# A change to a kernel

A Trainium2 kernel in Tile. Each change is traced through the code before it is run; then its result is given, and at the end why.

## The inputs

From the reference program:

~~~python
D_MODEL = 1024
BATCH = 1
SEQ = 2048
DEPTH = 1
HEAD_DIM = 64
N_MIXERS = 4
GROUP_WIDTH = D_MODEL // N_MIXERS
GROUP_HEADS = GROUP_WIDTH // HEAD_DIM
CHUNK = 128
POOL_WINDOWS = (2, 4, 8, 16)
POOL_GROUPS = len(POOL_WINDOWS)
POOL_GROUP_DIM = GROUP_WIDTH // POOL_GROUPS
WINDOW = 128
SWA_Q_HEADS = GROUP_HEADS
SWA_KV_HEADS = 2
SWA_GROUP = SWA_Q_HEADS // SWA_KV_HEADS
SB_HEADS = GROUP_HEADS
SB_BLOCK = 128
N_BUCKETS = 32
MAX_DISTANCE = 128
D_FF = ((8 * D_MODEL // 3 + 255) // 256) * 256
EPS = 1e-6
IN_SIZES = (GROUP_WIDTH, GROUP_WIDTH, GROUP_WIDTH,
            GROUP_WIDTH, SWA_KV_HEADS * HEAD_DIM, SWA_KV_HEADS * HEAD_DIM,
            GROUP_WIDTH, GROUP_WIDTH, GROUP_WIDTH)
D_IN = sum(IN_SIZES)
kernel_name = "hybrid_parallel_headgroup_trunk"
_first_inputs = setup_inputs
_narrow_inputs = setup_inputs
~~~

The reference program's inputs, by name, type and shape:

~~~text
x: float32 [1, 2048, 1024]
w_in: float32 [1, 1024, 2048]
w_out: float32 [1, 1024, 1024]
sgu_w: float32 [1, 4, 128, 128]
sgu_b: float32 [1, 4, 128]
pool_w: float32 [1, 4, 64, 64]
pool_scale: float32 [1, 256]
swa_sinks: float32 [1, 4]
rel_bias: float32 [32, 4]
mix_out_gain: float32 [1, 1024]
norm_mix: float32 [1, 1024]
norm_ffn: float32 [1, 1024]
w_gate_up: float32 [1, 1024, 5632]
w_down: float32 [1, 2816, 1024]
norm_final: float32 [1024]
~~~

## The kernel

This version passes the check below. Parts that the changes do not touch are left out, as marked.

~~~python
import math
from contextlib import ExitStack
import numpy as np
import concourse.bass as bass
import concourse.tile as tile
from concourse import mybir
F32 = mybir.dt.float32
F32R = mybir.dt.float32r
AF = mybir.ActivationFunctionType
ALU = mybir.AluOpType
PSUM = bass.MemoryType.PSUM
P = 128
T = 2048
D = 1024
# ... lines 15 to 17 left out
HD = 64
CH = 512
NCH = T // CH
NB = T // P
SUB = 256
NS = T // SUB
# ... lines 24 to 31 left out
def _constants():
    c = {}
    c["ident"] = np.eye(P, dtype=np.float32)
    c["ones"] = np.ones((P, P), np.float32)
    c["stack"] = np.concatenate([np.eye(HD, dtype=np.float32)] * 2, 0)
# ... lines 37 to 40 left out
    oh = np.zeros((32, 384), np.float32)
    oh[b[inside], j[inside]] = 1.0
    c["onehot"] = oh
# ... lines 44 to 47 left out
    for g in range(4):
        rows = slice((g % 2) * HD, (g % 2) * HD + HD)
# ... lines 50 to 54 left out
def _layout(inputs):
# ... lines 56 to 61 left out
    def cols(*ranges):
        return np.concatenate([w[:, :, lo:lo + n] for lo, n in ranges], 2)
    cm = [cols((o, P)) for o in (D_K, D_Q, B_IN, B_IN + P, D_K + P, D_Q + P, C_K, C_Q, C_Q + P)]
    a["w_cm"] = np.stack(cm, 0)
    a["w_v"] = cols((D_V, 256), (C_V, P))
    a["w_a"] = cols((A_U, 512))
# ... lines 68 to 84 left out
def build(nc, tc, A, upto=9):
    with ExitStack() as top:
        _build(nc, tc, A, top, upto)
def _build(nc, tc, A, top, upto):
    V, S, G = nc.vector, nc.scalar, nc.gpsimd
    def load(out, in_):
        nc.sync.dma_start(out, in_)
    const = top.enter_context(tc.tile_pool(name="const", bufs=1))
    dram = top.enter_context(tc.tile_pool(name="dram", bufs=1, space=bass.MemoryType.DRAM))
    yd = [dram.tile([CH, D], F32, name=f"yd{c}") for c in range(NCH)]
    vd = [dram.tile([CH, 256], F32, name=f"vd{c}") for c in range(NCH)]
    x2d = [dram.tile([CH, D], F32, name=f"x2d{c}") for c in range(NCH)]
    biasd = dram.tile([4, P, 384], F32, name="biasd")
    ident = const.tile([P, P], F32, name="ident")
    load(ident, A["c_ident"])
    ones = const.tile([P, P], F32, name="ones")
    load(ones, A["c_ones"])
    mhalf = const.tile([P, 16], F32, name="mhalf")
    G.memset(mhalf, -0.5)
    gmix = const.tile([P, KT], F32, name="gmix")
    load(gmix, A["norm_mix"])
    rx = const.tile([P, NB], F32, name="rx")
    def rstd(out, ss, n, pool):
        k = ss.shape[-1]
        t = pool.tile([P, k], F32, name="rs_t", tag=f"rs{k}", bufs=2)
        V.tensor_scalar(t, ss, 1.0 / n, EPS, op0=ALU.mult, op1=ALU.add)
# ... lines 111 to 118 stand in the diff
        for t in tfix:
            G.memset(t[:, CH:CH + 1], 1.0)
# ... lines 121 to 127 stand in the diff
                for i in range(2):
                    b = 2 * s + i
                    xt = pp.tile([P, D], F32, name="xt", tag="raw")
# ... lines 131 to 137 stand in the diff
                nc.tensor.matmul(bc[:, i * P:(i + 1) * P], ones, dg, start=True, stop=True)
            rbc = pp.tile([P, SUB], F32, name="rbc")
            S.copy(rbc, bc[:, :SUB])
            out = []
            for q in range(2):
                xr = pp.tile([P, 4, SUB], F32, name="xr", tag="raw")
                load(xr, A["xT"][q * CH:(q + 1) * CH, tok].rearrange("(k p) t -> p k t", p=P))
# ... lines 145 to 151 stand in the diff
            return out
        def split_w(pp, src, n, name):
            w = pp.tile([P, 2, KT, n], F32R, name=name, bufs=1)
            per = min(KT, D // n) if D % n == 0 else 2
            for k in range(0, KT, per):
                raw = pp.tile([P, per, n], F32, name="wraw", tag="raw")
                load(raw, src[:, k:k + per])
                S.copy(w[:, 0, k:k + per], raw)
                G.tensor_tensor(w[:, 1, k:k + per], raw, w[:, 0, k:k + per].bitcast(F32), op=ALU.subtract)
            return w
        def proj_cm(h, w):
            ps = psum.tile([P, CH], F32, name="ps", tag="mm")
            o = ps[:, :SUB]
            for k in range(KT):
                hk = h[k // 4][:, k % 4]
                nc.tensor.matmul(o, w[:, 0, k], hk[:, 0], start=k == 0, stop=False)
                nc.tensor.matmul(o, w[:, 0, k], hk[:, 1], start=False, stop=False)
                nc.tensor.matmul(o, w[:, 1, k], hk[:, 0], start=False, stop=k == KT - 1)
            return o
        def proj_tm(h, w, n, i):
            ps = psum.tile([P, CH], F32, name="ps", tag="mm")
            o = ps[:, :n]
            t = slice(i * P, (i + 1) * P)
            for k in range(KT):
                hk = h[k // 4][:, k % 4, :, t]
                nc.tensor.matmul(o, hk[:, 0], w[:, 0, k], start=k == 0, stop=False)
                nc.tensor.matmul(o, hk[:, 0], w[:, 1, k], start=False, stop=False)
                nc.tensor.matmul(o, hk[:, 1], w[:, 0, k], start=False, stop=k == KT - 1)
            return o
        def dup_q(ps, outs, cols):
            for h in range(2):
                q = outs[h]
                r = slice(h * HD, h * HD + HD)
                o = slice((1 - h) * HD, (1 - h) * HD + HD)
                S.copy(q[r, 0, cols], ps[r])
                V.tensor_tensor(q[r, 1, cols], ps[r], q[r, 0, cols].bitcast(F32), op=ALU.subtract)
                S.copy(q[o, 0, cols], ps[r])
                V.tensor_tensor(q[o, 1, cols], ps[r], q[r, 0, cols].bitcast(F32), op=ALU.subtract)
        def stack_k(ps, outs):
            for h in range(2):
                r = slice(h * HD, h * HD + HD)
                o = slice((1 - h) * HD, (1 - h) * HD + HD)
                S.copy(outs[h][r], ps[r])
                V.tensor_tensor(outs[h][o], ps[r], outs[h][r].bitcast(F32), op=ALU.subtract)
        def put_v(b, src):
            src = src.rearrange("p (h d) -> p h d", h=2)
            S.copy(vstack[:, b, :, 0:HD], src)
# ... lines 199 to 257 stand in the diff
        def store_y(s, lo, hi, tile_):
            half = slice((s % 2) * SUB, (s % 2 + 1) * SUB)
            load(yd[s // 2][half, lo:hi].rearrange("(b p) d -> p b d", p=P), tile_)
        def mixer_c(pp):
            sinks = pp.tile([P, 4], F32, name="sinks", bufs=1)
            load(sinks, A["swa_sinks"].broadcast_to([P, 4]))
            bias = pp.tile([P, 4, 256], F32, name="bias", bufs=1)
# ... lines 265 to 297 stand in the diff
                        zv = z.rearrange("p (h k) -> p h k", h=2)
                        for hd in range(2):
                            for u in range(2):
                                nc.tensor.matmul(zv[:, hd, lo:], q[hd][:, u, i * P:(i + 1) * P],
                                                 ck[g][:, i * P + lo:i * P + 256], start=u == 0, stop=u == 1)
                        V.scalar_tensor_tensor(lg[:, i, 2 * g:2 * g + 2, lo:], zv[:, :, lo:], 0.125,
# ... lines 304 to 309 stand in the diff
                V.tensor_tensor(nm, nm, sk, op=ALU.max)
                es = pp.tile([P, 2, 4], F32, name="es", tag="es")
                V.tensor_tensor(es, sk, nm, op=ALU.subtract)
                V.tensor_scalar(nm, nm, -1.0, None, op0=ALU.mult)
                S.activation(es, es, AF.Exp)
                su = pp.tile([P, 2, 4], F32, name="su", tag="su")
                for i in range(2):
                    for hd in range(4):
                        S.activation(lg[:, i, hd, :], lg[:, i, hd, :], AF.Exp, bias=nm[:, i, hd:hd + 1],
                                     accum_out=su[:, i, hd:hd + 1])
                V.tensor_tensor(su, su, es, op=ALU.add)
                V.reciprocal(su, su)
                yc = pp.tile([P, 2, 4, HD], F32, name="yc", tag="yc")
                for i in range(2):
# ... lines 324 to 330 stand in the diff
                            nc.tensor.transpose(tr[:, u * P:(u + 1) * P], lg[:, i, hd, u * P:(u + 1) * P], ident)
                        et = pp.tile([P, 256], F32, name="et", tag="et", bufs=3)
# ... lines 333 to 340 stand in the diff
                store_y(s, 512, 768, yc.rearrange("p b h d -> p b (h d)"))
            make_bias()
            return swa
        def mixer_a(pp):
            sgw = pp.tile([P, 4, P], F32, name="sgw", bufs=1)
            load(sgw, A["sgu_wT"])
            G.affine_select(out=sgw, in_=sgw, pattern=[[0, 4], [1, P]], compare_op=ALU.is_ge, fill=0.0, base=0,
                            channel_multiplier=-1)
            sgb = pp.tile([P, 4], F32, name="sgb", bufs=1)
            load(sgb, A["sgu_bT"])
            def gelu(ps, out):
                xs = pp.tile([P, 512], F32, name="xs", tag="ga")
                S.copy(xs, ps)
                q = pp.tile([P, 512], F32, name="gq", tag="gb")
                G.tensor_tensor(q, xs, xs, op=ALU.mult)
                V.tensor_scalar(q, q, 0.044715, 1.0, op0=ALU.mult, op1=ALU.add)
                G.tensor_tensor(q, q, xs, op=ALU.mult)
                S.activation(q, q, AF.Sigmoid, scale=GELU_C)
                G.tensor_tensor(out, q, xs, op=ALU.mult)
            def sgu(s, h, w):
                u = pp.tile([P, 2, 256], F32, name="u", tag="u")
# ... lines 362 to 367 stand in the diff
                    gv = g[:, 256:].rearrange("p (h d) -> p h d", h=4)
                    mu = pp.tile([P, 4], F32, name="mu", tag="mu")
                    V.tensor_reduce(mu, gv, axis=mybir.AxisListType.X, op=ALU.add)
                    V.tensor_scalar(mu, mu, -1.0 / HD, None, op0=ALU.mult)
                    mb = mu.rearrange("p (h o) -> p h o", o=1).broadcast_to([P, 4, HD])
                    V.tensor_tensor(gv, gv, mb, op=ALU.add)
                    sq = pp.tile([P, 256], F32, name="sq", tag="sq")
                    G.tensor_tensor(sq, g[:, 256:], g[:, 256:], op=ALU.mult)
                    vs = pp.tile([P, 4], F32, name="vs", tag="vs")
                    V.tensor_reduce(vs, sq.rearrange("p (h d) -> p h d", h=4), axis=mybir.AxisListType.X, op=ALU.add)
                    rv = pp.tile([P, 4], F32, name="rv", tag="rv")
                    rstd(rv, vs, HD, pp)
                    rb = rv.rearrange("p (h o) -> p h o", o=1).broadcast_to([P, 4, HD])
# ... lines 381 to 387 stand in the diff
                store_y(s, 0, 256, u)
            return sgu
        def mixer_b(pp):
            poolw = pp.tile([P, 2, P], F32, name="poolw", bufs=1)
            V.memset(poolw, 0.0)
            for g in range(4):
                r = slice((g % 2) * HD, (g % 2) * HD + HD)
                load(poolw[r, g // 2, r], A["pool_w"][g])
            pscale = pp.tile([P, 256], F32, name="pscale", bufs=1)
            load(pscale, A["pool_scale"].broadcast_to([P, 256]))
            pinv = pp.tile([P, 2], F32, name="pinv", bufs=1)
            load(pinv, A["c_inv"])
            phead = pp.tile([P, 2, 16], F32, name="phead", bufs=1)
            load(phead, A["c_head"])
            hist = [pp.tile([P, 16], F32, name=f"hist{t}", bufs=1) for t in range(2)]
            for t in range(2):
                V.memset(hist[t], 0.0)
            def pool(s, h, ws):
                yb = pp.tile([P, 2, 256], F32, name="yb", tag="yb")
# ... lines 407 to 412 stand in the diff
                    if s < NS - 1:
                        V.tensor_copy(hist[t], xs[:, SUB:])
                    cur = xs
                    sums = []
                    for step in ([1, 2] if t == 0 else [1, 2, 4, 8]):
                        nx = pp.tile([P, W], F32, name="pnx", tag="pb", bufs=3)
                        lo = 2 * step - 1
                        V.tensor_tensor(nx[:, lo:], cur[:, lo:], cur[:, lo - step:W - step], op=ALU.add)
                        sums.append(nx)
                        cur = nx
                    pl = pp.tile([P, SUB], F32, name="pl", tag="pc", bufs=1)
                    for half, sm in ((0, sums[-2]), (1, sums[-1])):
                        r = slice(half * HD, half * HD + HD)
                        V.scalar_tensor_tensor(pl[r], sm[r, 16:], pinv[r, t:t + 1], xs[r, 16:],
                                               op0=ALU.mult, op1=ALU.subtract)
# ... lines 428 to 434 stand in the diff
                    sc = pscale[:, t * P:(t + 1) * P].rearrange("p (o d) -> p o d", o=1).broadcast_to([P, 2, P])
                    V.tensor_tensor(yb[:, :, t * P:(t + 1) * P], o[:, :SUB].rearrange("p (i d) -> p i d", i=2), sc,
# ... lines 437 to 515 stand in the diff
                load(y, yd[b // 4][(b % 4) * P:(b % 4 + 1) * P, :])
                xr = op.tile([P, D], F32, name="xres", tag="xres")
                load(xr, A["x"][rows, :])
                ss = op.tile([P, 4], F32, name="oss", tag="oss")
                for m in range(4):
                    junk = op.tile([P, 256], F32, name="ojunk", tag="ojunk", bufs=1)
                    S.activation(junk, y[:, m * 256:(m + 1) * 256], AF.Square, accum_out=ss[:, m:m + 1])
                r = op.tile([P, 4], F32, name="orr", tag="orr")
                rstd(r, ss, 256, op)
                for m in range(4):
                    V.tensor_scalar(y[:, m * 256:(m + 1) * 256], y[:, m * 256:(m + 1) * 256], r[:, m:m + 1], None,
                                    op0=ALU.mult)
                yT = op.tile([P, KT, 2, P], F32R, name="yT", tag="yT")
                for half in range(2):
                    tr = psum.tile([P, CH], F32, name="ytr", tag="tr")
                    for k in range(4):
                        kk = half * 4 + k
                        nc.tensor.transpose(tr[:, k * P:(k + 1) * P], y[:, kk * P:(kk + 1) * P], ident)
                    trv = tr.rearrange("p (k t) -> p k t", k=4)
                    ks = slice(half * 4, half * 4 + 4)
                    S.copy(yT[:, ks, 0, :], trv)
                    V.tensor_tensor(yT[:, ks, 1, :], trv, yT[:, ks, 0, :].bitcast(F32), op=ALU.subtract)
                for half in range(2):
                    cs = slice(half * CH, (half + 1) * CH)
                    ps = psum.tile([P, CH], F32, name="ops", tag="mm")
                    for k in range(KT):
                        nc.tensor.matmul(ps, yT[:, k, 0, :], wo[k][:, 0, cs], start=k == 0, stop=False)
# ... lines 543 to 549 stand in the diff
        gffn = fp.tile([P, D], F32, name="gffn", bufs=1)
        load(gffn, A["norm_ffn"].broadcast_to([P, D]))
        gfin = fp.tile([P, D], F32, name="gfin", bufs=1)
        load(gfin, A["norm_final"].broadcast_to([P, D]))
        TB = 1024
        NT = TB // P
        def fsplit(src, n=D):
            raw = fp.tile([P, n], F32, name="fraw", tag="fraw", bufs=3)
            load(raw, src)
            w = fp.tile([P, 2, n], F32R, name="fw", tag="fw", bufs=6)
            S.copy(w[:, 0], raw)
            G.tensor_tensor(w[:, 1], raw, w[:, 0].bitcast(F32), op=ALU.subtract)
            return w
        def rnorm(xa, g, out, junk):
            ss = fp.tile([P, 1], F32, name="fss", tag="fss")
            S.activation(junk, xa, AF.Square, accum_out=ss)
            r = fp.tile([P, 1], F32, name="fr", tag="fr")
            rstd(r, ss, D, fp)
            V.scalar_tensor_tensor(out, xa, r, g, op0=ALU.mult, op1=ALU.mult)
        for blk in range(T // TB):
            xa = []
            hT = fp.tile([P, KT, 2, TB], F32R, name="hT", tag="hT", bufs=1)
            for i in range(NT):
                b = blk * NT + i
                x = fp.tile([P, D], F32, name="xa", tag="xa", bufs=NT)
                load(x, x2d[b // 4][(b % 4) * P:(b % 4 + 1) * P, :])
                xa.append(x)
                h2 = fp.tile([P, D], F32, name="h2", tag="h2", bufs=1)
                rnorm(x, gffn, h2, h2)
                for half in range(2):
                    tr = psum.tile([P, CH], F32, name="htr", tag="dn")
                    for k in range(4):
                        kk = half * 4 + k
                        nc.tensor.transpose(tr[:, k * P:(k + 1) * P], h2[:, kk * P:(kk + 1) * P], ident)
                    trv = tr.rearrange("p (k t) -> p k t", k=4)
                    ks = slice(half * 4, half * 4 + 4)
                    t = slice(i * P, (i + 1) * P)
                    S.copy(hT[:, ks, 0, t], trv)
                    V.tensor_tensor(hT[:, ks, 1, t], trv, hT[:, ks, 0, t].bitcast(F32), op=ALU.subtract)
            acts = []
            for f in range(NF):
                pss = []
                for u in range(2):
                    w = fsplit(A["w_gu"][f, :, u].rearrange("p k m -> p (k m)"))
                    pair = [psum.tile([P, CH], F32, name="gu", tag=f"gu{u}") for _ in range(2)]
                    for k in range(KT):
                        sl = slice(k * P, (k + 1) * P)
# ... lines 597 to 600 left out
                    pss.append(pair)
                a = fp.tile([P, 2, TB], F32R, name="act", tag="act", bufs=3)
                for n in range(2):
                    cs = slice(n * CH, (n + 1) * CH)
                    sg = fp.tile([P, CH], F32, name="sg", tag="sg")
                    S.activation(sg, pss[0][n], AF.Sigmoid)
                    V.tensor_tensor(sg, pss[0][n], sg, op=ALU.mult)
                    V.tensor_tensor(sg, pss[1][n], sg, op=ALU.mult)
                    S.copy(a[:, 0, cs], sg)
                    V.tensor_tensor(a[:, 1, cs], sg, a[:, 0, cs].bitcast(F32), op=ALU.subtract)
                acts.append((a, fsplit(A["w_down"][f * P:(f + 1) * P, :])))
                if len(acts) == 2 or f == NF - 1:
                    for i in range(NT):
                        t = slice(i * P, (i + 1) * P)
                        for n in range(2):
                            cs = slice(n * CH, (n + 1) * CH)
                            ps = psum.tile([P, CH], F32, name="dn", tag="dn")
                            m = [(a[:, ai, t], w[:, wi, cs]) for a, w in acts for ai, wi in ((0, 0), (0, 1), (1, 0))]
                            for q, (l, rr) in enumerate(m):
                                nc.tensor.matmul(ps, l, rr, start=q == 0, stop=q == len(m) - 1)
                            V.tensor_tensor(xa[i][:, cs], ps, xa[i][:, cs], op=ALU.add)
                    acts = []
            for i in range(NT):
                o = fp.tile([P, D], F32, name="fo", tag="h2", bufs=1)
                rnorm(xa[i], gfin, o, o)
                load(A["out"][blk * TB + i * P:blk * TB + (i + 1) * P, :], o)
def kernel(**inputs):
    import concourse.bacc as bacc
    from concourse.bass_utils import run_bass_kernel_spmd
    arrays = _layout(inputs)
    nc = bacc.Bacc("TRN2", target_bir_lowering=False, num_devices=1)
    A = {n: nc.dram_tensor("in_" + n, v.shape, mybir.dt.from_np(v.dtype), kind="ExternalInput").ap()
         for n, v in arrays.items()}
    A["out"] = nc.dram_tensor("out_0", (T, D), F32, kind="ExternalOutput").ap()
    with tile.TileContext(nc) as tc:
        build(nc, tc, A)
    r = run_bass_kernel_spmd(nc, [{"in_" + n: v for n, v in arrays.items()}], core_ids=[0])
    return r.results[0]["out_0"].reshape(1, T, D)
~~~

## The check

Each version is built for the chip and then run in the instruction-level simulator with its race detector on. The run must end, and the outputs must be finite and agree with the reference within bounds. A version can fail by a data race, a semaphore race, a deadlock, NaN or inf, wrong values, a read of memory that it has not written, or a refusal by the build. The simulator fills memory that was never written with NaN and refuses most reads of bytes that still belong to an earlier tile. Tile gives a tile its slot at its first write; tiles of one tag take their slots in the order in which the code first writes them, while other ready work may be reordered; a deadlock over slots is found when the kernel is built.

## Change 1, to the kernel above

~~~diff
--- before.py
+++ after.py
@@ -111,8 +111,9 @@
         G.tensor_tensor(out, t, mhalf[:, :k], op=ALU.pow)
     with ExitStack() as ph1:
         psum = ph1.enter_context(tc.tile_pool(name="psum1", bufs=2, space=PSUM))
-        c1 = ph1.enter_context(tc.tile_pool(name="c1", bufs=1, side="left"))
-        sb = ph1.enter_context(tc.tile_pool(name="sb", bufs=2, side="left"))
+        ph1sb = ExitStack()
+        c1 = ph1sb.enter_context(tc.tile_pool(name="c1", bufs=1, side="left"))
+        sb = ph1sb.enter_context(tc.tile_pool(name="sb", bufs=2, side="left"))
         stack = c1.tile([P, HD], F32, name="stack")
         load(stack, A["c_stack"])
         tfix = [c1.tile([P, CH + 1], F32, name=f"tfix{i}") for i in range(3)]
@@ -121,7 +122,7 @@
         tcount = [0]
         kstack = [c1.tile([P, T], F32R, name=f"kstack{h}") for h in range(2)]
         vstack = c1.tile([P, NB, 2, P], F32R, name="vstack")
-        def make_h(s, pp, first):
+        def make_h(s, pp, first, hb=4):
             tok = slice(s * SUB, (s + 1) * SUB)
             if first:
                 ss = pp.tile([P, 2], F32, name="ss")
@@ -131,7 +132,7 @@
                     load(xt, A["x"][b * P:(b + 1) * P, :])
                     S.activation(xt, xt, AF.Square, accum_out=ss[:, i:i + 1])
                 rstd(rx[:, 2 * s:2 * s + 2], ss, D, pp)
-            bc = psum.tile([P, CH], F32, name="bc", tag="mm")
+            bc = psum.tile([P, CH], F32, name="bc", tag="ms", bufs=1)
             for i in range(2):
                 dg = pp.tile([P, P], F32, name="dg")
                 V.tensor_scalar(dg, ident, rx[:, 2 * s + i:2 * s + i + 1], None, op0=ALU.mult)
@@ -145,7 +146,7 @@
                 for k in range(4):
                     V.scalar_tensor_tensor(xr[:, k], xr[:, k], gmix[:, 4 * q + k:4 * q + k + 1], rbc,
                                            op0=ALU.mult, op1=ALU.mult)
-                h = pp.tile([P, 4, 2, SUB], F32R, name="h", tag="h", bufs=4)
+                h = pp.tile([P, 4, 2, SUB], F32R, name="h", tag="h", bufs=hb)
                 S.copy(h[:, :, 0], xr)
                 G.tensor_tensor(h[:, :, 1], xr, h[:, :, 0].bitcast(F32), op=ALU.subtract)
                 out.append(h)
@@ -199,59 +200,71 @@
             V.tensor_tensor(vstack[:, b, :, HD:P], src, vstack[:, b, :, 0:HD].bitcast(F32), op=ALU.subtract)
         def stick(c, pair, q):
             ysb = sb.tile([P, 4, 2, HD], F32, name="ysb", tag="ysb", bufs=1)
-            for h in range(2):
-                acc = psum.tile([P, CH], F32, name="acc", tag="acc")
-                carry = [1.0] * 4
-                first = True
-                for j in range(c, -1, -1):
-                    wq = []
-                    for i in range(4):
-                        n = P * (i + 1) if j == c else CH
-                        c0 = CH - n
-                        z = psum.tile([P, CH], F32, name="z", tag="z")
-                        qs = slice(i * P, (i + 1) * P)
-                        ks = kstack[h][:, j * CH:j * CH + n]
-                        nc.tensor.matmul(z[:, :n], q[h][:, 0, qs], ks, start=True, stop=False)
-                        nc.tensor.matmul(z[:, :n], q[h][:, 1, qs], ks, start=False, stop=True)
-                        t = tfix[tcount[0] % 3]
-                        tcount[0] += 1
-                        S.activation(t[:, c0:CH], z[:, :n], AF.Sigmoid, scale=-0.125)
-                        s = sb.tile([P, CH], F32, name="s", tag="s", bufs=6)
-                        S.activation(s[:, c0:CH], z[:, :n], AF.Sigmoid, scale=0.125)
-                        if j == c:
-                            for tl, fill in ((t, 1.0), (s, 0.0)):
-                                G.affine_select(out=tl[:, CH - P:CH], in_=tl[:, CH - P:CH], pattern=[[-1, P]],
-                                                compare_op=ALU.is_gt, fill=fill, base=0, channel_multiplier=1)
-                        pr = sb.tile([P, CH + 1], F32, name="pr", tag="pr", bufs=3)
-                        V.tensor_tensor_scan(pr[:, c0:][:, ::-1], t[:, c0:][:, ::-1], t[:, c0:][:, ::-1],
-                                             carry[i], op0=ALU.mult, op1=ALU.bypass)
-                        if j > 0:
-                            carry[i] = sb.tile([P, 1], F32, name="cr", tag="cr", bufs=12)
-                            G.tensor_copy(carry[i], pr[:, c0:c0 + 1])
-                        V.tensor_tensor(s[:, c0:], s[:, c0:], pr[:, c0 + 1:], op=ALU.mult)
-                        wq.append(s)
-                    for kb in range(4):
-                        lo = kb if j == c else 0
-                        tr = psum.tile([P, CH], F32, name="tr", tag="tr")
-                        for i in range(lo, 4):
-                            col = (3 - i + kb) * P if j == c else kb * P
-                            nc.tensor.transpose(tr[:, i * P:(i + 1) * P], wq[i][:, col:col + P], ident)
-                        wt = sb.tile([P, 2, CH], F32R, name="wt", tag="wt", bufs=2)
-                        r = slice(lo * P, CH)
-                        S.copy(wt[:, 0, r], tr[:, r])
-                        V.tensor_tensor(wt[:, 1, r], tr[:, r], wt[:, 0, r].bitcast(F32), op=ALU.subtract)
-                        vs = vstack[:, 4 * j + kb, h, :]
-                        nc.tensor.matmul(acc[:, r], vs, wt[:, 0, r], start=first, stop=False)
-                        last = j == 0 and kb == 3
-                        nc.tensor.matmul(acc[:, r], vs, wt[:, 1, r], start=False, stop=last)
-                        first = False
+            acc = [None, None]
+            carry = [[1.0] * 4 for _ in range(2)]
+            def weights(h, j, i, out):
+                n = P * (i + 1) if j == c else CH
+                c0 = CH - n
+                z = psum.tile([P, CH], F32, name="z", tag="z")
+                qs = slice(i * P, (i + 1) * P)
+                ks = kstack[h][:, j * CH:j * CH + n]
+                nc.tensor.matmul(z[:, :n], q[h][:, 0, qs], ks, start=True, stop=False)
+                nc.tensor.matmul(z[:, :n], q[h][:, 1, qs], ks, start=False, stop=True)
+                t = tfix[tcount[0] % 3]
+                tcount[0] += 1
+                S.activation(t[:, c0:CH], z[:, :n], AF.Sigmoid, scale=-0.125)
+                w = sb.tile([P, CH], F32, name="s", tag="s", bufs=8)
+                S.activation(w[:, c0:], z[:, :n], AF.Sigmoid, scale=0.125)
+                if j == c:
+                    for tl, fill in ((t, 1.0), (w, 0.0)):
+                        G.affine_select(out=tl[:, CH - P:CH], in_=tl[:, CH - P:CH], pattern=[[-1, P]],
+                                        compare_op=ALU.is_gt, fill=fill, base=0, channel_multiplier=1)
+                pr = sb.tile([P, CH + 1], F32, name="pr", tag="pr", bufs=3)
+                V.tensor_tensor_scan(pr[:, c0:][:, ::-1], t[:, c0:][:, ::-1], t[:, c0:][:, ::-1],
+                                     carry[h][i], op0=ALU.mult, op1=ALU.bypass)
+                if j > 0:
+                    carry[h][i] = sb.tile([P, 1], F32, name="cr", tag="cr", bufs=12)
+                    G.tensor_copy(carry[h][i], pr[:, c0:c0 + 1])
+                V.tensor_tensor(w[:, c0:], w[:, c0:], pr[:, c0 + 1:], op=ALU.mult)
+                out.append(w)
+            def values(h, j, kb, wq):
+                lo = kb if j == c else 0
+                r = slice(lo * P, CH)
+                tr = psum.tile([P, CH], F32, name="tr", tag="tr")
+                for i in range(lo, 4):
+                    col = (3 - i + kb) * P if j == c else kb * P
+                    nc.tensor.transpose(tr[:, i * P:(i + 1) * P], wq[i][:, col:col + P], ident)
+                wt = sb.tile([P, 2, CH], F32R, name="wt", tag="wt", bufs=2)
+                S.copy(wt[:, 0, r], tr[:, r])
+                V.tensor_tensor(wt[:, 1, r], tr[:, r], wt[:, 0, r].bitcast(F32), op=ALU.subtract)
+                vs = vstack[:, 4 * j + kb, h, :]
+                first = j == c and kb == 0
+                if first:
+                    acc[h] = psum.tile([P, CH], F32, name="acc", tag="acc", bufs=1)
+                nc.tensor.matmul(acc[h][:, r], vs, wt[:, 0, r], start=first, stop=False)
+                nc.tensor.matmul(acc[h][:, r], vs, wt[:, 1, r], start=False, stop=j == 0 and kb == 3)
+            def finish(h):
                 accs = sb.tile([P, CH], F32, name="accs", tag="accs", bufs=1)
-                S.copy(accs, acc)
-                yp = psum.tile([P, CH], F32, name="yp", tag="acc")
+                S.copy(accs, acc[h])
+                yp = psum.tile([P, CH], F32, name="yp", tag="ms", bufs=1)
                 for i in range(4):
                     nc.tensor.matmul(yp[:, i * HD:(i + 1) * HD], accs[:, i * P:(i + 1) * P], stack,
                                      start=True, stop=True)
                 S.copy(ysb[:, :, h, :], yp[:, :4 * HD].rearrange("p (i d) -> p i d", d=HD))
+            groups = [(h, j) for h in range(2) for j in range(c, -1, -1)]
+            prev = None
+            for g in groups + [None]:
+                wq = []
+                for i in range(4):
+                    if g:
+                        weights(*g, i, wq)
+                        yield 0.45
+                    if prev:
+                        values(*prev[0], i, prev[1])
+                        yield 0.9
+                if prev and prev[0][1] == 0:
+                    finish(prev[0][0])
+                prev = (g, wq)
             col = 768 + pair * P
             load(yd[c][:, col:col + P].rearrange("(b p) d -> p b d", p=P),
                  ysb.rearrange("p b h d -> p b (h d)"))
@@ -265,33 +278,39 @@
             def make_bias():
                 rb = pp.tile([32, 4], F32, name="rb", tag="rb", bufs=1)
                 load(rb, A["rel_bias"])
-                oh = pp.tile([32, 384], F32, name="oh", tag="oh", bufs=1)
+                work = pp.tile([P, 4, 512], F32, name="bwork", tag="lg")
+                oh = work[:32, 0, :384]
                 load(oh, A["c_onehot"])
-                om = pp.tile([P, 384], F32, name="om", tag="om", bufs=1)
+                om = work[:, 1, :384]
                 load(om, A["c_outside"].broadcast_to([P, 384]))
                 for h in range(4):
-                    lh = pp.tile([32, P], F32, name="lh", tag="lh", bufs=1)
+                    lh = work[:32, 2, :P]
                     V.tensor_copy(lh, rb[:, h:h + 1].broadcast_to([32, P]))
-                    bp = psum.tile([P, CH], F32, name="bp", tag="mm")
+                    bp = psum.tile([P, CH], F32, name="bp", tag="ms", bufs=1)
                     nc.tensor.matmul(bp[:, :384], lh, oh, start=True, stop=True)
-                    bs = pp.tile([P, 384], F32, name="bs", tag="bs", bufs=1)
+                    bs = work[:, 3, :384]
                     V.tensor_tensor(bs, bp[:, :384], om, op=ALU.add)
                     load(biasd[h], bs)
                     flat = biasd[h].rearrange("p j -> (p j)")
                     load(bias[:, h, :], flat[127:127 + P * 383].rearrange("(p j) -> p j", j=383)[:, :256])
             ck = [pp.tile([P, P + SUB], F32R, name=f"ck{g}", bufs=1) for g in range(2)]
-            cv = pp.tile([P, NB, P], F32, name="cv", bufs=1)
-            for c in range(NCH):
-                load(cv[:, 4 * c:4 * c + 4, :], vd[c][:, P:].rearrange("(b p) d -> p b d", p=P))
-            def swa(s, h, w_k, w_q):
+            def swa(s, pp, w_k, w_q):
+                h = make_h(s, pp, False, 2)
+                yield 0.5
                 if s > 0:
                     for g in range(2):
                         V.tensor_copy(ck[g][:, 0:P], ck[g][:, SUB:].bitcast(F32))
                 stack_k(proj_cm(h, w_k), [ck[g][:, P:] for g in range(2)])
+                yield 2.6
+                cv = pp.tile([P, 3, P], F32, name="cv", tag="cv")
+                if s > 0:
+                    load(cv[:, 0, :], vd[(s - 1) // 2][(1 - s % 2) * SUB + P:(1 - s % 2) * SUB + 2 * P, P:])
+                load(cv[:, 1:3, :], vd[s // 2][(s % 2) * SUB:(s % 2 + 1) * SUB, P:].rearrange("(b p) d -> p b d", p=P))
                 lg = pp.tile([P, 2, 4, 256], F32, name="lg", tag="lg")
                 for g in range(2):
                     q = [pp.tile([P, 2, SUB], F32R, name="cq", tag="cq", bufs=4) for _ in range(2)]
                     dup_q(proj_cm(h, w_q[g]), q, slice(0, SUB))
+                    yield 2.6
                     for i in range(2):
                         lo = P if s == 0 and i == 0 else 0
                         z = psum.tile([P, CH], F32, name="zc", tag="z")
@@ -304,6 +323,7 @@
                                                bias[:, 2 * g:2 * g + 2, lo:], op0=ALU.mult, op1=ALU.add)
                         if lo:
                             V.memset(lg[:, i, 2 * g:2 * g + 2, :lo], NEG)
+                        yield 0.5
                 nm = pp.tile([P, 2, 4], F32, name="nm", tag="nm")
                 V.tensor_reduce(nm, lg, axis=mybir.AxisListType.X, op=ALU.max)
                 sk = sinks.rearrange("p (o h) -> p o h", o=1).broadcast_to([P, 2, 4])
@@ -324,7 +344,7 @@
                     b = 2 * s + i
                     blocks = [1] if b == 0 else [0, 1]
                     r = slice(blocks[0] * P, 256)
-                    o = psum.tile([P, CH], F32, name="o", tag="mm")
+                    o = psum.tile([P, CH], F32, name="o", tag="ms", bufs=1)
                     for hd in range(4):
                         tr = psum.tile([P, CH], F32, name="trc", tag="tr")
                         for u in blocks:
@@ -333,8 +353,9 @@
                         S.copy(et[:, r], tr[:, r])
                         for u in blocks:
                             nc.tensor.matmul(o[:, hd * HD:(hd + 1) * HD], et[:, u * P:(u + 1) * P],
-                                             cv[:, b - 1 + u, (hd // 2) * HD:(hd // 2 + 1) * HD],
+                                             cv[:, i + u, (hd // 2) * HD:(hd // 2 + 1) * HD],
                                              start=u == blocks[0], stop=u == 1)
+                        yield 0.45
                     ob = o[:, :256].rearrange("p (h d) -> p h d", h=4)
                     sb_ = su[:, i, :].rearrange("p (h o) -> p h o", o=1).broadcast_to([P, 4, HD])
                     V.tensor_tensor(yc[:, i], ob, sb_, op=ALU.mult)
@@ -362,6 +383,7 @@
                 v = pp.tile([P, 2, 256], F32, name="v", tag="v")
                 for i in range(2):
                     ps = proj_tm(h, w, 512, i)
+                    yield 5.2
                     g = pp.tile([P, 512], F32, name="g", tag="gc")
                     gelu(ps, g)
                     V.tensor_copy(u[:, i, :], g[:, 0:256])
@@ -381,7 +403,7 @@
                     V.tensor_tensor(v[:, i, :].rearrange("p (h d) -> p h d", h=4), gv, rb, op=ALU.mult)
                 for hd in range(4):
                     r = slice(hd * HD, (hd + 1) * HD)
-                    m = psum.tile([P, CH], F32, name="m", tag="mm")
+                    m = psum.tile([P, CH], F32, name="m", tag="ms", bufs=1)
                     mv = m[:, :P].rearrange("p (i d) -> p i d", i=2)
                     nc.tensor.matmul(mv, sgw[:, hd, :], v[:, :, r], start=True, stop=True)
                     V.scalar_tensor_tensor(u[:, :, r], mv, sgb[:, hd:hd + 1], u[:, :, r], op0=ALU.add, op1=ALU.mult)
@@ -407,6 +429,7 @@
                 W = SUB + 16
                 for t in range(2):
                     ps = proj_cm(h, ws[t])
+                    yield 2.6
                     xs = pp.tile([P, W], F32, name="pxs", tag="pa")
                     V.tensor_copy(xs[:, 0:16], hist[t])
                     S.copy(xs[:, 16:], ps)
@@ -428,7 +451,7 @@
                         if s == 0:
                             V.tensor_tensor(pl[r, :16], sm[r, 16:32], phead[r, t, :], op=ALU.mult)
                             V.tensor_tensor(pl[r, :16], pl[r, :16], xs[r, 16:32], op=ALU.subtract)
-                    o = psum.tile([P, CH], F32, name="po", tag="mm")
+                    o = psum.tile([P, CH], F32, name="po", tag="ms", bufs=1)
                     for i in range(2):
                         nc.tensor.matmul(o[:, i * P:(i + 1) * P], pl[:, i * P:(i + 1) * P], poolw[:, t, :],
                                          start=True, stop=True)
@@ -437,79 +460,20 @@
                                     op=ALU.mult)
                 store_y(s, 256, 512, yb)
             return pool
-        def new_q():
-            return [sb.tile([P, 2, CH], F32R, name="dq", tag="dq", bufs=4) for _ in range(2)]
-        def phase(name):
-            return tc.tile_pool(name=name, bufs=2, side="right", reuse_waits="tile")
-        with phase("ph0") as pp:
-            w_k = split_w(pp, A["w_cm"][0], P, "w_k")
-            w_q = split_w(pp, A["w_cm"][1], P, "w_q")
-            w_v = split_w(pp, A["w_v"], 384, "w_v")
-            w_b = [split_w(pp, A["w_cm"][2 + t], P, f"w_b{t}") for t in range(2)]
-            pool = mixer_b(pp)
-            for c in range(NCH):
-                q = new_q()
-                for s in (2 * c, 2 * c + 1):
-                    h = make_h(s, pp, True)
-                    tok = slice(s * SUB, (s + 1) * SUB)
-                    half = slice((s % 2) * SUB, (s % 2 + 1) * SUB)
-                    stack_k(proj_cm(h, w_k), [k[:, tok] for k in kstack])
-                    dup_q(proj_cm(h, w_q), q, half)
-                    vt = pp.tile([P, 2, 256], F32, name="vt")
-                    for i in range(2):
-                        ps = proj_tm(h, w_v, 384, i)
-                        put_v(2 * s + i, ps[:, 0:P])
-                        S.copy(vt[:, i, :], ps[:, P:])
-                    load(vd[c][half, :].rearrange("(b p) d -> p b d", p=P), vt)
-                    pool(s, h, w_b)
-                stick(c, 0, q)
-        with phase("ph1") as pp:
-            w_a = split_w(pp, A["w_a"], 512, "w_a")
-            w_k = split_w(pp, A["w_cm"][4], P, "w_k")
-            w_q = split_w(pp, A["w_cm"][5], P, "w_q")
-            sgu = mixer_a(pp)
-            for c in range(NCH):
-                q = new_q()
-                vt = pp.tile([P, 4, P], F32, name="vt", tag="vt")
-                load(vt, vd[c][:, 0:P].rearrange("(b p) d -> p b d", p=P))
-                for i in range(4):
-                    put_v(4 * c + i, vt[:, i, :])
-                for s in (2 * c, 2 * c + 1):
-                    h = make_h(s, pp, False)
-                    tok = slice(s * SUB, (s + 1) * SUB)
-                    half = slice((s % 2) * SUB, (s % 2 + 1) * SUB)
-                    if c == 0:
-                        sgu(s, h, w_a)
-                    stack_k(proj_cm(h, w_k), [k[:, tok] for k in kstack])
-                    dup_q(proj_cm(h, w_q), q, half)
-                    if c > 0:
-                        sgu(s, h, w_a)
-                stick(c, 1, q)
-        with phase("ph2") as pp:
-            w_k = split_w(pp, A["w_cm"][6], P, "w_k")
-            w_q = [split_w(pp, A["w_cm"][7 + g], P, f"w_q{g}") for g in range(2)]
-            swa = mixer_c(pp)
-            for s in range(NS):
-                swa(s, make_h(s, pp, False), w_k, w_q)
-        if upto == 1:
-            with tc.tile_pool(name="dbg", bufs=2, side="right") as dp:
-                for b in range(NB):
-                    t = dp.tile([P, D], F32, name="t")
-                    load(t, yd[b // 4][(b % 4) * P:(b % 4 + 1) * P, :])
-                    load(A["out"][b * P:(b + 1) * P, :], t)
-            return
-        with tc.tile_pool(name="op", bufs=2, side="right", reuse_waits="tile") as op:
+        emitted = [0]
+        def out_proj(op):
             gout = op.tile([P, KT], F32, name="gout", bufs=1)
             load(gout, A["mix_out_gain"])
             wo = []
             for k in range(KT):
-                raw = op.tile([P, D], F32, name="oraw", tag="oraw")
+                raw = op.tile([P, D], F32, name="oraw", tag="oraw", bufs=1)
                 load(raw, A["w_out"][k * P:(k + 1) * P, :])
                 w = op.tile([P, 2, D], F32R, name="wo", tag=f"wo{k}", bufs=1)
                 S.activation(w[:, 0], raw, AF.Copy, scale=gout[:, k:k + 1])
                 V.scalar_tensor_tensor(w[:, 1], raw, gout[:, k:k + 1], w[:, 0].bitcast(F32),
                                        op0=ALU.mult, op1=ALU.subtract)
                 wo.append(w)
+            yield 0.0
             for b in range(NB):
                 rows = slice(b * P, (b + 1) * P)
                 y = op.tile([P, D], F32, name="y", tag="y")
@@ -543,7 +507,122 @@
                         nc.tensor.matmul(ps, yT[:, k, 0, :], wo[k][:, 1, cs], start=False, stop=False)
                         nc.tensor.matmul(ps, yT[:, k, 1, :], wo[k][:, 0, cs], start=False, stop=k == KT - 1)
                     V.tensor_tensor(xr[:, cs], ps, xr[:, cs], op=ALU.add)
+                    yield 5.5
                 load(x2d[b // 4][(b % 4) * P:(b % 4 + 1) * P, :], xr)
+                emitted[0] = b + 1
+                yield 0.0
+        def new_q():
+            return [sb.tile([P, 2, CH], F32R, name="dq", tag="dq", bufs=4) for _ in range(2)]
+        def phase(name):
+            return tc.tile_pool(name=name, bufs=2, side="right", reuse_waits="tile")
+        def drain(gen):
+            for _ in gen:
+                pass
+        def merge(main, fill, ratio):
+            due = 0.0
+            for cost in main:
+                due += cost * ratio
+                while due > 0:
+                    got = next(fill, None)
+                    if got is None:
+                        due = -1e9
+                    else:
+                        due -= got
+        def tokens(s):
+            return slice(s * SUB, (s + 1) * SUB), slice((s % 2) * SUB, (s % 2 + 1) * SUB)
+        q = {}
+        with phase("ph0") as pp:
+            w_k = split_w(pp, A["w_cm"][0], P, "w_k")
+            w_q = split_w(pp, A["w_cm"][1], P, "w_q")
+            w_v = split_w(pp, A["w_v"], 384, "w_v")
+            w_b = [split_w(pp, A["w_cm"][2 + t], P, f"w_b{t}") for t in range(2)]
+            pool = mixer_b(pp)
+            def feed0(c):
+                q[c] = new_q()
+                for s in (2 * c, 2 * c + 1):
+                    h = make_h(s, pp, True)
+                    yield 0.5
+                    tok, half = tokens(s)
+                    stack_k(proj_cm(h, w_k), [k[:, tok] for k in kstack])
+                    yield 2.6
+                    dup_q(proj_cm(h, w_q), q[c], half)
+                    yield 2.6
+                    vt = pp.tile([P, 2, 256], F32, name="vt")
+                    for i in range(2):
+                        ps = proj_tm(h, w_v, 384, i)
+                        put_v(2 * s + i, ps[:, 0:P])
+                        S.copy(vt[:, i, :], ps[:, P:])
+                        yield 3.9
+                    load(vd[c][half, :].rearrange("(b p) d -> p b d", p=P), vt)
+                    yield from pool(s, h, w_b)
+            drain(feed0(0))
+            for c in range(NCH - 1):
+                f = feed0(c + 1)
+                merge(stick(c, 0, q[c]), f, 38.0 / (10.8 * (c + 1)))
+                drain(f)
+        with phase("ph1") as pp:
+            w_a = split_w(pp, A["w_a"], 512, "w_a")
+            w_k = split_w(pp, A["w_cm"][4], P, "w_k")
+            w_q = split_w(pp, A["w_cm"][5], P, "w_q")
+            sgu = mixer_a(pp)
+            hs = {}
+            def gate1(c):
+                for s in (2 * c, 2 * c + 1):
+                    hs[s] = make_h(s, pp, False)
+                    yield 0.5
+                    yield from sgu(s, hs[s], w_a)
+            def feed1(c):
+                q[c] = new_q()
+                vt = pp.tile([P, 4, P], F32, name="vt", tag="vt", bufs=1)
+                load(vt, vd[c][:, 0:P].rearrange("(b p) d -> p b d", p=P))
+                for i in range(4):
+                    put_v(4 * c + i, vt[:, i, :])
+                for s in (2 * c, 2 * c + 1):
+                    tok, half = tokens(s)
+                    if c > 0:
+                        hs[s] = make_h(s, pp, False)
+                        yield 0.5
+                    stack_k(proj_cm(hs[s], w_k), [k[:, tok] for k in kstack])
+                    yield 2.6
+                    dup_q(proj_cm(hs[s], w_q), q[c], half)
+                    yield 2.6
+                    if c > 0:
+                        yield from sgu(s, hs[s], w_a)
+            f = gate1(0)
+            merge(stick(NCH - 1, 0, q[NCH - 1]), f, 0.5)
+            drain(f)
+            drain(feed1(0))
+            for c in range(NCH - 1):
+                f = feed1(c + 1)
+                merge(stick(c, 1, q[c]), f, 34.0 / (10.8 * (c + 1)))
+                drain(f)
+        with phase("ph2") as pp:
+            w_k = split_w(pp, A["w_cm"][6], P, "w_k")
+            w_q = [split_w(pp, A["w_cm"][7 + g], P, f"w_q{g}") for g in range(2)]
+            swa = mixer_c(pp)
+            done = [0]
+            def feed2():
+                for s in range(NS):
+                    yield from swa(s, pp, w_k, w_q)
+                    done[0] = s + 1
+            f = feed2()
+            merge(stick(NCH - 1, 1, q[NCH - 1]), f, 1.5)
+            ph1sb.close()
+            with tc.tile_pool(name="op", bufs=2, side="left", reuse_waits="tile") as op:
+                o = out_proj(op)
+                next(o)
+                for cost in f:
+                    due = cost * 2.0
+                    while due > 0 and emitted[0] < 4 * (done[0] // 2):
+                        due -= next(o)
+                drain(o)
+        if upto == 1:
+            with tc.tile_pool(name="dbg", bufs=2, side="right") as dp:
+                for b in range(NB):
+                    t = dp.tile([P, D], F32, name="t")
+                    load(t, yd[b // 4][(b % 4) * P:(b % 4 + 1) * P, :])
+                    load(A["out"][b * P:(b + 1) * P, :], t)
+            return
     with ExitStack() as ph3:
         psum = ph3.enter_context(tc.tile_pool(name="psum3", bufs=2, space=PSUM, reuse_waits="tile"))
         fp = ph3.enter_context(tc.tile_pool(name="fp", bufs=2, side="left", reuse_waits="tile"))
~~~

### Trace

1. Hunks in order.
 - `c1`, `sb` move to `ph1sb`, which is closed early.
 - `make_h` gains `hb`; `bc` moves to PSUM tag `ms`, bufs=1.
 - `stick` becomes a generator: `s` bufs 6 to 8, `acc` bufs=1, `yp` on `ms`, values one group behind weights.
 - `make_bias` scratch becomes slices of one `lg`-tag tile; `bp` on `ms`.
 - `cv` becomes a per-step [P,3,P] tile; `o`, `m`, `po` go to `ms`; yields are added.
 - The phases are interleaved by `merge`; `out_proj` runs in a left-side pool `op` while `ph2` is open.

2. PSUM banks: `mm` 2, `z` 2, `tr` 2, `acc` 1, `ms` 1, so 8 of 8. Every `ms` tile states bufs=1. No bank is over-allocated.

3. Weights and values for c=0: groups are (0,0),(1,0),None. Trip 0 makes four `w`; trip 1 makes the four of h=1 while `values(0,0,kb)` reads the first four; trip 2 has g None and reads h=1. Then `finish(1)` runs and prev becomes (None, []), after which the loop ends. For c=3 there are 8 groups and 9 trips. Eight `s` slots hold two groups; the ninth `w` comes after kb=3 of the oldest group. No slot is needed before its last reader is in the code.

4. Does any transpose read an unwritten part of `w`? On the diagonal `w[:, c0:]` is written with c0=(3-i)*128, and `values` takes i from kb up with col=(3-i+kb)*128, which is at least c0. Off the diagonal c0=0. `first` is j==c and kb==0, where lo=0, so the start matmul covers all 512 columns. Later matmuls accumulate in `acc`'s own bank, so the bank-wide clear by another group's start flag, which the Trainium skill's PSUM page describes, cannot reach it. `carry[h][i]` is written at j and read at j-1; at most about 8 of 12 `cr` slots are live.

5. q, k and v across interleaving: `dq` has 4 slots, two per chunk. `feed0(c+1)` writes q[c+1] while `stick(c)` reads q[c]; q[c+2] comes after that stick ends. The feed writes `kstack` tokens of chunk c+1, and stick reads chunks up to c. `stick(3,0)` is merged only with `gate1(0)`, which touches neither `kstack` nor `vstack`; `feed1(0)` follows it. hs[0] and hs[1] are exactly the four `h` slots and are both reused by `feed1(0)` before new ones. The data order holds.

6. `sgu` and `pool` hold an `mm` tile over a yield. The stick uses `z`, `tr`, `acc`, `ms`, never `mm`, so nothing intervenes in that tag.

7. Can `o`, held on `ms` across `yield 0.45`, deadlock with `yp`? The dangerous case is f suspended inside `o` when stick ends: `yp` would wait for `o`, the `op` tiles over the closed `sb` would wait for `yp`, and a `ytr` on `tr` could stand before the next `trc` that `o` needs. So the costs are counted. Main for c=3: 32*0.45+32*0.9=43.2, times 1.5 is 64.8. One swa: 0.5+2.6+2*(2.6+0.5+0.5)+8*0.45=13.9. Four make 55.6; 9.2 remain. Inside the fifth the sums go 0.5, 3.1, 5.7, 6.2, 6.7, 9.3, so f stops after the second `dup_q`, with no `o` open. For `finish(0)`: main 1.8+4*5.4=23.4, times 1.5 is 35.1, less 27.8 is 7.3, stopping at the same 9.3 point. Both `yp` tiles precede the next `o`. The suspicion closes by those numbers.

8. Left pool closing: `merge` exhausts `stick` before `ph1sb.close()`. The rest of f uses `pp`, const tiles and psum, none of `c1` or `sb`. `op` has reuse_waits="tile" and closes before `ph2`. The left stack is popped in order.

9. `out_proj` gating: the first `next(o)` ends after the weights. Block b starts only when b < 4*(done//2), so both swa steps of its `yd` chunk are already in the code. `next(o)` never meets exhaustion, because emitted=16 stops the while and `yield 0.0` follows the last block. `ps` is consumed before `yield 5.5`, and no `ms` tile is used there. Other `yd` columns come from phases already finished, or from `stick(3,1)`, also finished.

10. `cv` indices: slot 0 is block 2s-1. For s even, rows 384:512 of chunk s/2-1; for s odd, rows 128:256 of the same chunk. i+u replaces b-1+u with offset 2s-1, the same block. At s=0, i=0 only u=1 is used, so unwritten slot 0 is not read; i=1 reads slots 1 and 2.

11. `bwork`: `oh`, `om`, `lh`, `bs` are disjoint quarters 0 to 3 of a [P,4,512] tile, all starting at partition 0, each written before `bp`'s matmul or add reads it. It has 8192 bytes, as has `lg` (2*4*256*4), and two slots exist. In ph2 `h` with hb=2 is read last at the second `dup_q`, before the next `make_h`.

12. Space, with 32-byte padding. Left: const 1184; c1 256+6240+16384+16384=39264; sb 2048+16384+6240+384+8192+2048+16384=51680; total 92128. ph0: weights 57344, raw 8192, h 32768, the rest 20192, so 118496; sum 210624. ph1: weights 49152, raw 8192, dg and rbc 3072, h 32768, sgw and sgb 2080, ga/gb/gc 12288, u and v 8192, sq 2048, vt 2048, small 256, so 120096; sum 212224. The Trainium skill's SBUF page gives about 208 KiB usable, here taken as about 212,800. It fits with about 600 bytes left; `vt` at bufs=1 is what makes room. In ph2, pp is 94464; with the left 92128 that is 186592, and with `op` 103648 plus const it is 199296.

13. Names: `feed0`, `feed1` and `feed2` see `pp`, `w_k`, `w_q` late, but each is drained inside its own phase. `merge` sets due to -1e9 on exhaustion, so `next(fill, None)` ends cleanly.

14. Weighing: no certain fault appears. The riskiest access is `yp` against `o` on the single `ms` bank before `ph1sb.close()`, closed by the cost count in step 7. The remaining doubt is the margin of about 600 bytes in ph1. The forecast is a pass.

Verdict before the run: it passes the check (chance of passing: 82 in 100).

### Result

The version passed the check.

## Why change 1 passed

A near version produced NaN or inf:

~~~text
NonfiniteError: yd3_63 has 32768 nan elements, 25%
~~~

From that version to this one:

~~~diff
--- before.py
+++ after.py
@@ -511,4 +511,5 @@
                 load(x2d[b // 4][(b % 4) * P:(b % 4 + 1) * P, :], xr)
                 emitted[0] = b + 1
+                yield 0.0
         def new_q():
             return [sb.tile([P, 2, CH], F32R, name="dq", tag="dq", bufs=4) for _ in range(2)]
~~~

The place most easily broken is the join between `out_proj` and `feed2`. Block b loads `y` from `yd[b // 4]`, whose columns 512:768 `swa` stores through `store_y`. The guard `emitted[0] < 4 * (done[0] // 2)` is tested only between calls of `next(o)`, so each block must end on a pause. The `yield 0.0` after `emitted[0] = b + 1` gives that pause.

Without it, the call that finishes block b runs on into block b+1, up to its first `yield 5.5`, with no test between. By count, ten yields of s=4 remain after the merge, and each later yield makes at most one call. Call 17 falls in s=5 and starts block 8, whose rows s=4 has already stored. The next call waits until `done` is 6. Call 25 falls at the eighth yield of s=6, finishes block 11 and starts block 12, before s=6 has stored its rows.

That fits "yd3_63 has 32768 nan elements, 25%": 128 rows by 256 columns of a 128 by 1024 load, likely columns 512:768. The rules are code order (the load is emitted before the store) and the check's statement that unwritten memory holds NaN.

On a chip. No chip run of this version is shown, and a pass in the simulator leaves that open.

The trace in hindsight. Step 9 decided this risk: "Block b starts only when b < 4*(done//2)" is true here. It did not name the `yield 0.0` after `emitted[0] = b + 1` as what makes it true, using that yield only for exhaustion.

Step 9 is false in "emitted=16 stops the while". Inside the loop `done` is at most 7, so the guard stops at 12; blocks 12 to 15 come from `drain(o)`.

Step 14 ranked `yp` against `o` as riskiest, while the near run failed at the guard. The recounts of step 7 (43.2, 64.8, stop at 9.3) and step 12 (212224 bytes, about 600 left) agree with the code. The pass settles that the build accepts this space and finds no slot deadlock.

To carry over. When a generator's work is gated by a test between `next` calls, check that it pauses after updating its counter and before the next item's first read, and count the calls to the first item whose producer is unfinished.
